# A change to a kernel

A Trainium2 kernel in raw Bass. Each change is traced through the code before it is run; then its result is given, and at the end why.

## The inputs

From the reference program:

~~~python
D_MODEL = 1024
BATCH = 1
SEQ = 512
DEPTH = 2
HEAD_DIM = 64
N_DIFF = 4
DIFF_V = 2 * HEAD_DIM
N_FOX = 8
N_SB = 8
N_BRANCH = 3
D_FF = 2816
Q_BLOCK = 128
EPS = 1e-6
SUBLN_EPS = 1e-5
A_QK = N_DIFF * 2 * HEAD_DIM
W_A = N_DIFF * DIFF_V
W_B = N_FOX * HEAD_DIM
W_C = N_SB * HEAD_DIM
IN_SIZES = (A_QK, A_QK, W_A, W_B, W_B, W_B, N_FOX, W_C, W_C, W_C, N_BRANCH * D_MODEL)
N_IN = 9 * 512 + N_FOX + N_BRANCH * D_MODEL
kernel_name = "hybrid_diff_fox_stickbreak_macaron"
_drawn_inputs = setup_inputs
def setup_inputs(seed: int = 0) -> dict:
    key = jax.random.key(seed)
    ks = jax.random.split(key, 24)
    f32 = jnp.float32
    def nrm(k, shape, fan_in):
        return jax.random.normal(k, shape, f32) * fan_in ** -0.5
    def gain(k, shape):
        return 1.0 + 0.05 * jax.random.normal(k, shape, f32)
    return {
        "x": jax.random.normal(ks[0], (BATCH, SEQ, D_MODEL), f32),
        "ffn1_norm": gain(ks[1], (DEPTH, D_MODEL)),
        "ffn1_w1": nrm(ks[2], (DEPTH, D_MODEL, D_FF), D_MODEL),
        "ffn1_w3": nrm(ks[3], (DEPTH, D_MODEL, D_FF), D_MODEL),
        "ffn1_w2": nrm(ks[4], (DEPTH, D_FF, D_MODEL), D_FF),
        "mix_norm": gain(ks[5], (DEPTH, D_MODEL)),
        "w_in": nrm(ks[6], (DEPTH, D_MODEL, N_IN), D_MODEL),
        "forget_bias": jax.random.uniform(ks[7], (DEPTH, N_FOX), f32, 1.0, 4.0),
        "diff_lq1": 0.1 * jax.random.normal(ks[8], (DEPTH, HEAD_DIM), f32),
        "diff_lk1": 0.1 * jax.random.normal(ks[9], (DEPTH, HEAD_DIM), f32),
        "diff_lq2": 0.1 * jax.random.normal(ks[10], (DEPTH, HEAD_DIM), f32),
        "diff_lk2": 0.1 * jax.random.normal(ks[11], (DEPTH, HEAD_DIM), f32),
        "diff_subln": gain(ks[12], (DEPTH, DIFF_V)),
        "proj_a": nrm(ks[13], (DEPTH, W_A, D_MODEL), W_A),
        "proj_b": nrm(ks[14], (DEPTH, W_B, D_MODEL), W_B),
        "proj_c": nrm(ks[15], (DEPTH, W_C, D_MODEL), W_C),
        "w_out": nrm(ks[16], (DEPTH, D_MODEL, D_MODEL), D_MODEL),
        "ffn2_norm": gain(ks[17], (DEPTH, D_MODEL)),
        "ffn2_w1": nrm(ks[18], (DEPTH, D_MODEL, D_FF), D_MODEL),
        "ffn2_w3": nrm(ks[19], (DEPTH, D_MODEL, D_FF), D_MODEL),
        "ffn2_w2": nrm(ks[20], (DEPTH, D_FF, D_MODEL), D_FF),
        "final_norm": gain(ks[21], (D_MODEL,)),
    }
def setup_inputs(seed=0):
    import zlib
    import numpy as np
    out = dict(_drawn_inputs(seed))
    spreads = {}
    factors = {'diff_lq1': 3.531, 'diff_lk2': 3.203}
    for name, (base, spread) in spreads.items():
        noise = np.random.default_rng([zlib.crc32(name.encode()), seed]).standard_normal(out[name].shape)
        drawn = base * np.exp(spread * noise) if base else spread * noise
        out[name] = __import__('jax').numpy.asarray(drawn.astype(out[name].dtype))
    for name, factor in factors.items():
        out[name] = (out[name] * factor).astype(out[name].dtype)
    return out
~~~

## The kernel

This version passes the check below. Parts that the changes do not touch are left out, as marked.

~~~python
from contextlib import ExitStack, contextmanager
import math
import numpy as np
import concourse.bass as bass
from concourse import mybir
F32 = mybir.dt.float32
F32R = mybir.dt.float32r
BF16 = mybir.dt.bfloat16
F16 = mybir.dt.float16
ACT = mybir.ActivationFunctionType
ALU = mybir.AluOpType
AX_X = mybir.AxisListType.X
P = 128
D_MODEL, SEQ, DEPTH, D_FF = 1024, 512, 2, 2816
HEAD = 64
N_DIFF, N_FOX, N_SB = 4, 8, 8
EPS, SUBLN_EPS = 1e-6, 1e-5
ND = D_MODEL // P
NF = D_FF // P
NQ = SEQ // P
NT = 4
SCALE = 1.0 / math.sqrt(HEAD)
LN_EXP = "natural_log_exp_and_others"
NEG = -1.0e30
UNIT = 8
# ... lines 26 to 31 left out
LAYER_UNITS = 2 * (FFN_A_UNITS + W2_UNITS * ND) + HEAD_UNITS * NT + TAIL_UNITS * ND // 2 + OUT_UNITS
# ... lines 33 to 47 left out
P_END = P_WF + DEPTH * ND * N_FOX
# ... lines 49 to 57 left out
class Counts:
# ... lines 59 to 69 left out
    def skip(self, sem, n=1):
        self.more[sem] += n
    def next(self, sem, n=1):
        self.more[sem] += n
        return self.value(sem)
    def peek(self, sem, n=1):
        return self.value(sem, n)
# ... lines 77 to 93 left out
def trunk(nc, x, stream, params, lambdas, const, const_r, const_b, out):
    ctx = ExitStack()
    with ctx:
        def sb(name, cols, dt=F32):
            return ctx.enter_context(nc.sbuf_tensor(name, [P, cols], dt))
        O_HI, O_LO = 0, 3 * NT * SEQ
# ... lines 100 to 113 left out
        rstd = sb("rstd", SEQ)
        area = sb("area", AREA, F32R)
        v_area = sb("v_area", V_COLS, F32R)
        scratch = sb("scratch", 8 * SEQ)
# ... lines 118 to 123 left out
        par = sb("par", P_END)
# ... lines 125 to 136 left out
            at = QK + (branch * 5 + hd) * SEQ
            return area[:, at:at + SEQ]
        def k_both(branch, hd):
            at = QK + (branch * 5 + 2 + hd) * SEQ
            return area[:, at:at + SEQ]
        def q_rest(branch):
            at = QK + (branch * 5 + 4) * SEQ
            return area[:, at:at + SEQ]
        bias_r = area[:, R_ROWS:R_ROWS + SEQ]
        def l_rows(slot):
            return area[:, L_ROWS + slot * SEQ:L_ROWS + (slot + 1) * SEQ]
        def val(branch, part):
            at = V_AT[branch] + part * (V_AT[branch + 1] - V_AT[branch]) // 2
            return v_area[:, at:at + (V_AT[branch + 1] - V_AT[branch]) // 2]
        def val_block(branch, head, part, j):
            at = j * P if branch == 0 else j * 3 * HEAD + head * HEAD
# ... lines 153 to 160 stand in the diff
        acc = tile(7)
        ps = ctx.enter_context(nc.psum_tensor("ps", [P, 8, SEQ], F32))
        AUX, OB, SB0 = 2, 3, 4
        def slot(w, k, b=0):
            return w[:, (k * UNIT + b) * P:(k * UNIT + b + 1) * P]
        def stick_bank(j):
            spare = P if j == NQ - 1 else 0
            return ps[:, SB0 + j, spare:spare + (NQ - j) * P]
        def sem(name):
            return ctx.enter_context(nc.semaphore(name))
        x_landed = [sem(f"x_landed{k}") for k in range(2)]
        small_landed = sem("small_landed")
        const_set = sem("const_set")
        landed = [sem(f"landed{k}") for k in range(SLOTS)]
        w_hi_set = sem("w_hi_set")
        w_set = sem("w_set")
        unit_done = sem("unit_done")
        vec_done = sem("vec_done")
# ... lines 179 to 186 left out
        rstd_set = sem("rstd_set")
# ... lines 188 to 200 left out
        staged = sem("staged")
        qk_hi_set = sem("qk_hi_set")
        qk_set = sem("qk_set")
# ... lines 204 to 207 left out
        score_set = sem("score_set")
        max_set = sem("max_set")
        exp_set = sem("exp_set")
        prob_set = sem("prob_set")
# ... lines 212 to 224 left out
        proj_mm = sem("proj_mm")
        tail_read = sem("tail_read")
        m_mid = sem("m_mid")
        m_hi_set = sem("m_hi_set")
        m_set = sem("m_set")
        y_set = sem("y_set")
        stored = sem("stored")
        block = ctx.enter_context(nc.Block())
        @block.sync
        def _(sp):
            half = ND * SEQ // 2
            sp.dma_start(par[:], params).then_inc(x_landed[0], 16)
            sp.dma_start(cst[:], const).then_inc(x_landed[0], 16)
            sp.dma_start(h[:, 0:half], x[:, 0:half]).then_inc(x_landed[0], 16)
            counts = Counts(sp, [w_set])
            def load(unit, k):
                sp.dma_start(w_raw[:, k * UNIT * P:(k + 1) * UNIT * P], stream[unit, :, :]).then_inc(landed[k], 16)
            load(0, 0)
            sp.dma_start(h[:, half:], x[:, half:]).then_inc(x_landed[1], 16)
            load(1, 1)
            load(2, 2)
            sp.dma_start(scratch[:, 0:ROUNDED * P], const_r).then_inc(small_landed, 16)
            sp.dma_start(scratch[:, 1024:1024 + 2 * SEQ], const_b).then_inc(small_landed, 16)
            sp.dma_start(scratch[:, 5 * SEQ:6 * SEQ], lambdas).then_inc(small_landed, 16)
            with counts.turns(0, N_UNITS // SLOTS) as i:
                for k in range(SLOTS):
                    sp.wait_ge(w_set, counts.next(w_set))
# ... lines 252 to 261 stand in the diff
        def _(pool):
            pool.memset(v_area[:].bitcast(F32), 0.0).then_inc(zeros_set, 1)
        @block.tensor
        def _(pe):
            c = Counts(pe, [w_set, u_set, acc_set, rstd_set, up_set, g_set, h_set, wf_set, staged,
                            rows_set, qk_set, v_set, exp_set, prob_set, pt_set, o_sq, o_rstd, o_set,
                            tail_read, m_set])
            def three(dst, hi, lo, x_hi, x_lo, start, stop, **kw):
                pe.matmul(dst, hi, x_hi, start=start, stop=False, **kw)
                pe.matmul(dst, hi, x_lo, start=False, stop=False, **kw)
                return pe.matmul(dst, lo, x_hi, start=False, stop=stop, **kw)
            def u(k):
                return u_hi[:, k * SEQ:(k + 1) * SEQ], u_lo[:, k * SEQ:(k + 1) * SEQ]
            def u_unit(bank, k, part=(0, UNIT), first=False):
                if part[0] == 0:
                    pe.wait_ge(w_set, c.next(w_set))
# ... lines 278 to 286 left out
            def ffn():
                pe.wait_ge(up_set, c.next(up_set))
                u_unit(0, 0, first=True).then_inc(unit_done, 1)
                sum_of_squares()
                u_unit(1, 1).then_inc(unit_done, 2)
                c.skip(w_set)
                with c.turns(0, NF // 3) as _i:
                    for f in range(3):
                        pe.wait_ge(up_set, c.next(up_set))
                        pair = (f + 1) % 3
                        u_unit(2 * pair, 2 * f % SLOTS).then_inc(unit_done, 1)
                        u_unit(2 * pair + 1, (2 * f + 1) % SLOTS).then_inc(unit_done, 1)
                pe.wait_ge(rstd_set, c.next(rstd_set))
                with c.turns(0, ND // 2) as _i:
                    for d in range(2):
                        pe.wait_ge(h_set, c.next(h_set))
                        for k in range(W2_UNITS):
                            pe.wait_ge(w_set, c.next(w_set))
                            for b in range(min(UNIT, NF - k * UNIT)):
                                f = k * UNIT + b
                                if f == 0:
                                    pe.wait_ge(g_set, c.peek(g_set, NF - 3))
                                elif f >= NF - 3:
                                    pe.wait_ge(g_set, c.peek(g_set, f + 1))
                                last = three(ps[:, 6 + d, :], slot(w_hi, k, b), slot(w_lo, k, b),
                                             g_hi(f), g_lo(f), start=f == 0, stop=f == NF - 1)
                            last.then_inc(unit_done, 1)
                c.skip(g_set, NF)
# ... lines 315 to 323 left out
            def scores(branch, hd, rows):
                a, q, k = half(hd), q_twice(branch, hd), k_both(branch, hd)
                for i in range(NQ):
# ... lines 327 to 331 left out
                    pe.matmul(ps[:, SB0 + i, m], ident_b, causal_b, start=False, stop=True).then_inc(score_set, 1)
            def turn_probs(buf):
                for i in range(NQ):
                    pe.wait_ge(prob_set, c.next(prob_set))
# ... lines 336 to 359 left out
            def stick_scores(hd):
                a, q, k = half(hd), q_twice(2, hd), k_both(2, hd)
                for j in range(NQ):
# ... lines 363 to 365 left out
                    pe.matmul(dst, k[a, m], q_rest(2)[a, SEQ - n:], start=False, stop=True).then_inc(score_set, 1)
# ... lines 367 to 378 left out
                pe.wait_ge(o_sq, c.next(o_sq))
                pe.matmul(ps[:, bank, :], ones, tile(7), start=True, stop=True).then_inc(o_ms, 1)
            def unit(k, first_block=0, end=UNIT, first=False):
                last = u_unit(k % 2, k % SLOTS, (first_block, end), first)
                if end == UNIT:
                    last.then_inc(unit_done, 1)
            def rest_of_tile(unit):
                pe.wait_ge(staged, c.next(staged, 2))
                unit(0, 0, 3)
                turn_values(0)
                unit(0, 3, 6)
                turn_probs(1)
                unit(0, 6)
                unit(1, 0, 1)
                weighted(1, 1, False, True)
# ... lines 394 to 404 stand in the diff
                    pe.wait_ge(staged, c.next(staged))
                    unit(2)
                    turn_probs(0)
                else:
                    unit(0, first=True)
                    sum_of_squares()
                    forget()
                    unit(1)
                    pe.wait_ge(staged, c.next(staged))
                    unit(2)
                pe.wait_ge(staged, c.next(staged))
                unit(3, 0, 4)
                if before:
                    weighted(0, 0, True, True)
                pe.wait_ge(qk_set, c.next(qk_set, 2))
                stick_scores(0)
                unit(3, 4, 5)
                if before:
                    diff_norm()
                unit(3, 5)
                pe.wait_ge(staged, c.next(staged))
                unit(4, 0, 3)
# ... lines 427 to 429 left out
                unit(4, 3, 5)
                stick_sums()
                unit(4, 5)
                pe.wait_ge(staged, c.next(staged))
                unit(5, 0, 2)
                weighted(2, 0, True, False)
                stick_scores(1)
                unit(5, 2)
                pe.wait_ge(staged, c.next(staged))
                unit(6, 0, 6)
                stick_sums()
                unit(6, 6)
                pe.wait_ge(staged, c.next(staged))
                unit(7, 0, 3)
                weighted(2, 1, False, True)
                pe.wait_ge(rows_set, c.next(rows_set))
                pe.wait_ge(qk_set, c.next(qk_set, 2))
                scores(1, 0, 0)
                turn_values(1)
                unit(7, 3)
                pe.wait_ge(staged, c.next(staged))
                unit(8, 0, 2)
                turn_probs(0)
                unit(8, 2)
# ... lines 454 to 456 left out
                c.skip(exp_set, 2 * NQ)
            def mixer():
                heads(False)
                with c.turns(1, NT) as _t:
                    heads(True)
                def gate(k, first_block=0, end=UNIT):
                    last = u_unit(k, k, (first_block, end))
                    if end == UNIT:
                        last.then_inc(unit_done, 1)
                rest_of_tile(gate)
                pe.wait_ge(v_set, c.peek(v_set))
# ... lines 468 to 473 left out
                c.skip(o_rstd)
                tail()
            def branch_products(k0, b0, banks, waits):
                for n, branch in enumerate(TAIL_ORDER):
                    if branch == 0:
                        pe.wait_ge(o_set, c.peek(o_set))
                    pe.wait_ge(tail_read, c.peek(tail_read, waits[n]))
                    for k in range(NT):
                        b = b0 + n * NT + k
# ... lines 483 to 485 left out
                        at = (branch * NT + k) * SEQ
                        last = three(ps[:, banks[n], :], slot(w_hi, s, b), slot(w_lo, s, b),
                                     area[:, O_HI + at:O_HI + at + SEQ], area[:, O_LO + at:O_LO + at + SEQ],
                                     start=k == 0, stop=k == NT - 1)
                        if b == UNIT - 1 or k == NT - 1:
                            last.then_inc(unit_done if b == UNIT - 1 else proj_mm, 1)
            def tail():
# ... lines 493 to 495 left out
                def gates(before):
                    for k in range(3):
                        pe.wait_ge(tail_read, c.peek(tail_read, before + k))
                        u_unit(k, k).then_inc(unit_done, 1)
                with c.turns(0, ND // 2 - 1) as _i:
# ... lines 501 to 503 left out
                    c.skip(tail_read, 12)
                products()
                gates(10)
                c.skip(tail_read, 12)
# ... lines 508 to 515 left out
                for d in range(2):
                    pe.wait_ge(h_set, c.next(h_set))
                    pe.wait_ge(tail_read, c.peek(tail_read, (2, 7)[d]))
                    pe.wait_ge(w_set, c.next(w_set))
                    out_blocks(d, range(UNIT - 1))
                for d in range(2):
                    out_blocks(d, (UNIT - 1,)).then_inc(unit_done, 1)
                for d in range(2, ND):
                    pe.wait_ge(h_set, c.next(h_set))
                    pe.wait_ge(w_set, c.next(w_set))
                    out_blocks(d, range(UNIT)).then_inc(unit_done, 1 if d < ND - 1 else 2)
                c.skip(w_set)
# ... lines 528 to 533 left out
        def times(gain):
            return par[:, bass.ds(gain, 1)]
# ... lines 536 to 542 left out
        def wf_source(layer, k):
            at = P_WF + layer * (ND * N_FOX) + k * N_FOX
            return par[:, bass.ds(at, N_FOX)].unsqueeze(1).broadcast_to([P, P // N_FOX, N_FOX])
# ... lines 546 to 557 left out
        def _(act):
            c = Counts(act, [*landed, unit_done, act_done, h_set, ms_set, gate_in, hid_set, forget_in,
                             staged, turned, score_set, max_set, probs_turned, sp_set, stick_set, o_mm, o_ms,
                             o_norm, tail_read, m_mid])
            def hi(dst, src):
                return act.activation(dst, src, ACT.Copy)
            def split(k, after=True):
                if after:
                    act.wait_ge(unit_done, c.next(unit_done))
                act.wait_ge(landed[k], c.next(landed[k], 16))
                hi(w_hi[:, k * UNIT * P:(k + 1) * UNIT * P], w_raw[:, k * UNIT * P:(k + 1) * UNIT * P]
                   ).then_inc(w_hi_set, 1)
# ... lines 570 to 576 left out
            def norm():
                act.preload_act_table_set(LN_EXP)
                act.wait_ge(ms_set, c.next(ms_set))
                act.activation(rstd[:], ps[:, 7, :], ACT.Ln, bias=cst[:, C_EPS:C_EPS + 1],
                               scale=1.0 / D_MODEL).then_inc(act_done, 1)
                act.wait_ge(act_done, c.next(act_done))
                act.activation(rstd[:], rstd[:], ACT.Exp, scale=-0.5).then_inc(rstd_set, 1)
            def hidden(at, k0, k1):
                split(k0)
                act.wait_ge(gate_in, c.next(gate_in))
                act.activation(tile(2), tile(0), ACT.Silu).then_inc(gate_out, 1)
                split(k1)
                act.wait_ge(hid_set, c.next(hid_set))
                hi(area[:, bass.ds(at, SEQ)], tile(3)).then_inc(g_hi_set, 1)
            def ffn(gain):
# ... lines 592 to 594 left out
                split(2)
# ... lines 596 to 598 left out
                with c.turns(0, ND // 2) as i:
                    for d in range(2):
                        for k in range(W2_UNITS):
                            split(k)
                        follow((i * 2 + d) * SEQ, gain + (i * 2 + d))
            def forget(layer):
# ... lines 605 to 609 left out
                split_qk(2, 0, 0)
# ... lines 611 to 618 left out
            def split_qk(branch, which, k):
                split(k % SLOTS)
                qk_hi(branch, which, k)
            def qk_hi(branch, which, k):
                act.wait_ge(staged, c.next(staged))
                for hd in range(2):
                    src = tile(k % 2)[half(hd), :]
                    if which == 0:
                        hi(q_twice(branch, hd)[half(1 - hd), :], src)
                        last = hi(q_twice(branch, hd)[half(hd), :], src)
                    else:
                        last = hi(k_both(branch, hd)[half(hd), :], src)
                last.then_inc(qk_hi_set, 1)
            def exps(buf):
                for i in range(NQ):
                    act.wait_ge(max_set, c.next(max_set))
                    act.activation(query_block(buf, i), ps[:, SB0 + i, 0:(i + 1) * P], ACT.Exp,
                                   bias=neg_max(buf, i), accum_out=total(buf, i)).then_inc(exp_set, 1)
# ... lines 637 to 640 left out
            def stick_logs():
                for step in range(NQ + 2):
                    if step < NQ:
                        act.wait_ge(score_set, c.next(score_set))
# ... lines 645 to 669 left out
                    for hd in range(2):
                        hi(half_val(branch, hd, 0), half_tile(hd)).then_inc(v_hi_set, 1)
            def output_hi(branch, t):
                at = (t + branch * NT) * SEQ + O_HI
                if branch == 0:
                    act.wait_ge(o_norm, c.next(o_norm))
                    hi(area[:, bass.ds(at, SEQ)], tile(7)).then_inc(o_hi_set, 1)
                else:
                    act.wait_ge(o_mm, c.next(o_mm))
                    hi(area[:, bass.ds(at, SEQ)], ps[:, OB, :]).then_inc(o_hi_set, 1)
            def output_square():
                act.wait_ge(o_mm, c.next(o_mm))
                act.activation(tile(7), ps[:, OB, :], ACT.Square).then_inc(o_sq, 1)
            def output_rstd(bank=AUX):
                act.wait_ge(o_ms, c.next(o_ms))
                act.activation(tile(7), ps[:, bank, :], ACT.Ln, bias=cst[:, C_EPS + 1:C_EPS + 2],
# ... lines 686 to 704 stand in the diff
                split(2)
                if before:
                    turned_hi()
                    output_square()
                stick_logs()
                if before:
                    output_rstd()
                softplus_hi()
                if before:
                    output_hi(0, t - 1)
# ... lines 715 to 724 stand in the diff
                split_qk(0, 0, 6)
                output_hi(2, t)
                c.skip(score_set, NQ)
                exps(0)
                values_hi(1)
                split_qk(0, 2, 7)
                turned_hi()
                c.skip(staged)
                split(2)
                c.skip(score_set, NQ)
                exps(1)
            def mixer(layer, gain):
                forget(layer)
# ... lines 738 to 747 stand in the diff
                    for k in range(3):
                        if splits:
                            split(k)
                        act.wait_ge(tail_read, c.next(tail_read))
                        act.activation(tile(1 + k), tile(6 * (k % 2)), ACT.Sigmoid).then_inc(gate_out, 1)
                def mixed_hi(at):
                    c.skip(tail_read, 3)
                    act.wait_ge(m_mid, c.next(m_mid))
                    hi(area[:, bass.ds(at, SEQ)], tile(4)).then_inc(m_hi_set, 1)
                def pair(at):
                    split(0)
                    mixed_hi(at + M_HI)
                    split(1)
                    split(2)
                    gates()
                    mixed_hi(at + (M_HI + SEQ))
                act.preload_act_table(ACT.Sigmoid)
                gates(splits=False)
                with c.turns(0, ND // 2 - 1) as i:
                    pair(i * (2 * SEQ))
                    gates()
                pair((ND - 2) * SEQ)
                for d in range(ND):
                    split(d % SLOTS)
                    follow(d * SEQ, gain + d)
                split(2)
            c.skip(h_set, 2)
            c.skip(tail_read, 9)
            for k in range(2):
# ... lines 777 to 783 stand in the diff
                    act.wait_ge(acc_set, d - 3)
                act.activation(first_square(d), h[:, d * SEQ:(d + 1) * SEQ], ACT.Square).then_inc(sq_set, 1)
            act.wait_ge(small_landed, 16 * 3)
            hi(cst_b[:], scratch[:, 0:IN_BF16 * P])
            hi(cst_r[:], scratch[:, IN_BF16 * P:ROUNDED * P]).then_inc(const_set, 1)
            act.wait_ge(lam_in, 1)
            act.activation(lam[:, 4:8], lam[:, 8:12], ACT.Exp).then_inc(lam_out, 1)
            act.wait_ge(zeros_set, 1)
            with c.turns(0, DEPTH) as layer:
                ffn(layer * (3 * ND) + (P_GAIN + ND))
                mixer(layer, layer * (3 * ND) + (P_GAIN + 2 * ND))
                ffn(layer * (3 * ND) + (P_GAIN + 3 * ND))
            norm()
        @block.vector
        def _(dve):
            c = Counts(dve, [w_hi_set, unit_done, vec_done, h_set, sq_set, acc_set, u_hi_set, rstd_set, gate_out,
                             gate_in, up_set, g_hi_set, wf_hi_set, forget_mm, forget_in, forget_out, qk_hi_set,
                             v_hi_set, score_set, exp_set, log_set, pt_hi_set, o_rstd, o_norm, o_hi_set,
                             proj_mm, tail_read, m_mid, m_hi_set, prob_set])
            def lo(dst, src, hi_part):
                return dve.tensor_tensor(dst, src, hi_part.bitcast(F32), ALU.subtract)
            def split(k):
                dve.wait_ge(w_hi_set, c.next(w_hi_set))
                at = slice(k * UNIT * P, (k + 1) * UNIT * P)
                lo(w_lo[:, at], w_raw[:, at], w_hi[:, at]).then_inc(w_set, 1)
            def u_part(at, gain):
                dve.wait_ge(u_hi_set, c.next(u_hi_set))
                dve.scalar_tensor_tensor(u_lo[:, bass.ds(at, SEQ)], h[:, bass.ds(at, SEQ)], times(gain),
                                         u_hi[:, bass.ds(at, SEQ)].bitcast(F32), ALU.mult, ALU.subtract
                                         ).then_inc(u_set, 1)
            def add_square(square):
                dve.wait_ge(sq_set, c.next(sq_set))
                dve.tensor_tensor(acc, acc, square, ALU.add).then_inc(acc_set, 1)
                dve.wait_ge(acc_set, c.next(acc_set))
            def update(at, bank, factor, gain):
                dve.scalar_tensor_tensor(h[:, bass.ds(at, SEQ)], ps[:, bank, :], factor,
                                         h[:, bass.ds(at, SEQ)], ALU.mult, ALU.add).then_inc(h_set, 1)
                dve.wait_ge(h_set, c.next(h_set))
                u_part(at, gain)
                add_square(SQ)
            def hidden(at, pair, k0, k1):
                a, b, e, v = tile(0), tile(1), tile(2), tile(3)
                dve.wait_ge(unit_done, c.next(unit_done))
                dve.tensor_tensor(a, ps[:, 2 * pair, :], rstd[:], ALU.mult).then_inc(gate_in, 1)
                c.skip(gate_in)
                split(k0)
                dve.wait_ge(unit_done, c.next(unit_done))
                dve.tensor_tensor(b, ps[:, 2 * pair + 1, :], rstd[:], ALU.mult).then_inc(up_set, 1)
# ... lines 832 to 834 left out
                split(k1)
                dve.wait_ge(g_hi_set, c.next(g_hi_set))
                lo(area[:, bass.ds(at + SEQ, SEQ)], v, area[:, bass.ds(at, SEQ)]).then_inc(g_set, 1)
            def ffn(gain):
                dve.wait_ge(rstd_set, c.next(rstd_set))
                hidden(0, 0, 0, 1)
                dve.wait_ge(unit_done, c.next(unit_done))
                split(2)
# ... lines 843 to 847 left out
                with c.turns(0, ND // 2) as i:
                    for d in range(2):
                        for k in range(W2_UNITS - 1):
                            dve.wait_ge(unit_done, c.next(unit_done))
                            split(k)
                        dve.wait_ge(unit_done, c.next(unit_done))
                        update((i * 2 + d) * SEQ, 6 + d, 0.5, gain + (i * 2 + d))
                        split(2)
            def forget(layer):
# ... lines 857 to 863 left out
                stage_qk(2, 0, 0)
# ... lines 865 to 869 left out
                dve.tensor_tensor(y, ps[:, AUX, :], rstd[:], ALU.mult).then_inc(vec_done, 1)
                dve.wait_ge(vec_done, c.next(vec_done))
                dve.tensor_scalar(y, y, par[:, bass.ds(layer + P_FB, 1)], None, ALU.add).then_inc(forget_in, 1)
                dve.wait_ge(forget_in, c.next(forget_in))
                dve.tensor_scalar(neg, y, -1.0, 0.0, ALU.mult, ALU.max).then_inc(vec_done, 1)
                dve.wait_ge(vec_done, c.next(vec_done))
                dve.wait_ge(forget_out, c.next(forget_out))
                dve.tensor_tensor_scan(run, soft, neg, 0.0, ALU.add, ALU.add).then_inc(forget_in, 1)
                dve.wait_ge(forget_in, c.next(forget_in))
                dve.wait_ge(forget_out, c.next(forget_out))
                run_hi = l_rows(1).bitcast(F32)
                lo(soft, run, l_rows(1)).then_inc(vec_done, 1)
                dve.wait_ge(vec_done, c.next(vec_done))
                def mask(k):
                    return cst[:, C_MASK + k:C_MASK + k + 1]
                dve.scalar_tensor_tensor(bias_l[:], run_hi, mask(0), base_l[:], ALU.mult, ALU.add).then_inc(vec_done, 1)
                dve.wait_ge(vec_done, c.next(vec_done))
                dve.scalar_tensor_tensor(bias_l[:], soft, mask(1), bias_l[:], ALU.mult, ALU.add).then_inc(vec_done, 1)
                dve.wait_ge(vec_done, c.next(vec_done))
                dve.scalar_tensor_tensor(neg, run_hi, mask(2), base_r[:], ALU.mult, ALU.add).then_inc(vec_done, 1)
                dve.wait_ge(vec_done, c.next(vec_done))
                dve.scalar_tensor_tensor(bias_r, soft, mask(3), neg, ALU.mult, ALU.add).then_inc(vec_done, 1)
                dve.wait_ge(vec_done, c.next(vec_done))
            def stage(k, scale):
                dve.wait_ge(unit_done, c.next(unit_done))
                dve.scalar_tensor_tensor(tile(k % 2), ps[:, k % 2, :], scale, rstd[:], ALU.mult, ALU.mult
                                         ).then_inc(staged, 1)
                split(k % SLOTS)
            def stage_qk(branch, which, k):
                stage(k, SCALE if which == 0 else 1.0)
                qk_lo(branch, which, k)
            def qk_lo(branch, which, k):
                dve.wait_ge(qk_hi_set, c.next(qk_hi_set))
                for hd in range(2):
                    src = tile(k % 2)[half(hd), :]
                    if which == 0:
                        last = lo(q_rest(branch)[half(hd), :], src, q_twice(branch, hd)[half(hd), :])
                    else:
                        last = lo(k_both(branch, hd)[half(1 - hd), :], src, k_both(branch, hd)[half(hd), :])
                last.then_inc(qk_set, 1)
            def rows(head, slot_):
                dve.tensor_scalar(l_rows(slot_), bias_l[:], cst[:, bass.ds(head + C_SEL, 1)], None, ALU.mult
                                  ).then_inc(rows_set, 1)
            def block_max(buf, i):
                dve.wait_ge(score_set, c.next(score_set))
                top = stat[:, 24 + i:25 + i]
                dve.reduce_max(top, ps[:, SB0 + i, 0:(i + 1) * P], AX_X).then_inc(vec_done, 1)
                dve.wait_ge(vec_done, c.next(vec_done))
                dve.tensor_scalar(neg_max(buf, i), top, -1.0, None, ALU.mult).then_inc(max_set, 1)
            def softmax(buf, done):
                for i in range(NQ + 1):
                    if i < NQ:
                        block_max(buf, i)
                    if i > 0:
                        dve.wait_ge(exp_set, c.next(exp_set))
                        dve.reciprocal(inverse(buf, i - 1), total(buf, i - 1)).then_inc(vec_done, 1)
                        dve.wait_ge(vec_done, c.next(vec_done))
                        q = query_block(buf, i - 1)
                        dve.tensor_scalar(q, q, inverse(buf, i - 1), None, ALU.mult).then_inc(done, 1)
                        c.skip(done)
            def difference(layer):
                dve.wait_ge(vec_done, c.peek(vec_done, 0))
                for i in range(NQ + 1):
                    if i < NQ:
                        block_max(1, i)
                    if i > 0:
# ... lines 936 to 941 left out
                        dve.scalar_tensor_tensor(query_block(0, i - 1), query_block(1, i - 1), inverse(1, i - 1),
                                                 query_block(0, i - 1), ALU.mult, ALU.add).then_inc(prob_set, 1)
# ... lines 944 to 947 left out
            def stick_softplus():
                c.skip(score_set, NQ)
# ... lines 950 to 964 left out
                    dve.wait_ge(v_hi_set, c.next(v_hi_set))
                    lo(val(0, 1), ps[:, AUX, :], val(0, 0)).then_inc(v_set, 1)
                else:
                    dve.wait_ge(v_hi_set, c.next(v_hi_set, 2))
                    for hd in range(2):
                        last = lo(half_val(branch, hd, 1), half_tile(hd), half_val(branch, hd, 0))
                    last.then_inc(v_set, 1)
            def output_lo(branch, t, layer):
                at = (t + branch * NT) * SEQ
                src = ps[:, OB, :]
                if branch == 0:
                    dve.wait_ge(o_rstd, c.next(o_rstd))
                    dve.scalar_tensor_tensor(tile(7), ps[:, OB, :], lam[:, bass.ds(layer + 2, 1)], tile(7),
                                             ALU.mult, ALU.mult).then_inc(o_norm, 1)
                    dve.wait_ge(o_norm, c.next(o_norm))
# ... lines 980 to 996 stand in the diff
                if before:
                    turned_lo()
                stick_softplus()
                if before:
                    output_lo(0, t - 1, layer)
# ... lines 1002 to 1010 stand in the diff
                stage_qk(0, 0, 6)
                output_lo(2, t, layer)
                softmax(0, prob_set)
                values_lo(1)
                rows(t * 2 + 1, 1)
                stage_qk(0, 2, 7)
                turned_lo()
# ... lines 1018 to 1026 stand in the diff
                        dve.wait_ge(unit_done, c.next(unit_done))
                    elif k == 2:
                        dve.wait_ge(gate_out, c.peek(gate_out))
                    dve.tensor_tensor(tile(6 * (k % 2)), ps[:, k, :], rstd[:], ALU.mult).then_inc(tail_read, 1)
                    c.skip(tail_read)
                    if splits:
                        split(k)
                dve.wait_ge(gate_out, c.next(gate_out, 3))
            def mix(banks, at, inside):
                m, part = tile(4), tile(5)
                for b in range(3):
                    if b in inside:
                        dve.wait_ge(proj_mm, c.next(proj_mm))
                    elif inside == (0, 2):
                        dve.wait_ge(unit_done, c.next(unit_done))
                    dve.tensor_tensor(part if b else m, tile(1 + b), ps[:, banks[b], :], ALU.mult
                                      ).then_inc(tail_read, 1)
                    dve.wait_ge(tail_read, c.next(tail_read))
                    if b:
                        done = m_mid if b == 2 else vec_done
                        dve.tensor_tensor(m, m, part, ALU.add).then_inc(done, 1)
                        dve.wait_ge(done, c.next(done))
                    if b == 1 and inside == (0, 2):
                        split(0)
                dve.wait_ge(m_hi_set, c.next(m_hi_set))
                lo(area[:, bass.ds(at + M_LO, SEQ)], m, area[:, bass.ds(at + M_HI, SEQ)]).then_inc(m_set, 1)
            def mixer(layer, gain):
                forget(layer)
# ... lines 1055 to 1061 stand in the diff
                def pair(at):
                    mix((5, 6, 3), at, (0, 2))
                    used(1)
                    used(2)
                    gates()
                    mix((7, 4, 5), at + SEQ, (1,))
                gates(splits=False)
                with c.turns(0, ND // 2 - 1) as i:
                    pair(i * (2 * SEQ))
                    gates()
                pair((ND - 2) * SEQ)
                dve.memset(acc, 0.0).then_inc(vec_done, 1)
                dve.wait_ge(vec_done, c.next(vec_done))
                for d in range(ND):
                    dve.wait_ge(unit_done, c.next(unit_done))
                    update(d * SEQ, 6 + d % 2, 1.0, gain + d)
                    split(d % SLOTS)
                dve.wait_ge(unit_done, c.next(unit_done))
                split(2)
            dve.sem_inc(up_set, 3)
            dve.sem_inc(h_set, 2)
            dve.sem_inc(o_set, 1)
            dve.sem_inc(tail_read, 9)
            c.skip(up_set, 3)
            c.skip(h_set, 2)
            c.skip(tail_read, 9)
            dve.memset(acc, 0.0).then_inc(vec_done, 1)
            dve.wait_ge(vec_done, c.next(vec_done))
            for k in range(2):
# ... lines 1091 to 1097 stand in the diff
            dve.wait_ge(small_landed, 16 * 3)
            n = DEPTH * 2
            pairs = tile(4)[:, 0:n * HEAD]
            dve.tensor_tensor(pairs, SQ[:, 0:n * HEAD], SQ[:, n * HEAD:2 * n * HEAD], ALU.mult).then_inc(vec_done, 1)
            dve.wait_ge(vec_done, c.next(vec_done))
            dve.reduce_sum(lam[:, 8:8 + n], pairs.rearrange("p (a b) -> p a b", b=HEAD), AX_X).then_inc(lam_in, 1)
            dve.wait_ge(lam_out, 1)
            for layer in range(DEPTH):
                e = 4 + 2 * layer
                dve.tensor_tensor(lam[:, layer:layer + 1], lam[:, e + 1:e + 2], lam[:, e:e + 1], ALU.subtract).then_inc(vec_done, 1)
                dve.wait_ge(vec_done, c.next(vec_done))
                dve.tensor_scalar(lam[:, layer:layer + 1], lam[:, layer:layer + 1], -lam_init(layer), None,
                                  ALU.add).then_inc(vec_done, 1)
                dve.wait_ge(vec_done, c.next(vec_done))
                dve.tensor_scalar(lam[:, 2 + layer:3 + layer], par[:, P_SUBLN + layer:P_SUBLN + layer + 1],
                                  1.0 - lam_init(layer), None, ALU.mult).then_inc(vec_done, 1)
                dve.wait_ge(vec_done, c.next(vec_done))
            dve.tensor_copy(base_l[:], scratch[:, 1024:1024 + SEQ])
            dve.tensor_copy(base_r[:], scratch[:, 1024 + SEQ:1024 + 2 * SEQ]).then_inc(const_set, 1)
            with c.turns(0, DEPTH) as layer:
                ffn(layer * (3 * ND) + (P_GAIN + ND))
                mixer(layer, layer * (3 * ND) + (P_GAIN + 2 * ND))
                ffn(layer * (3 * ND) + (P_GAIN + 3 * ND))
# ... lines 1121 to 1127 stand in the diff
    c = np.zeros((P, C_END), np.float32)
    c[:, C_IDENT:C_IDENT + P] = k == q
    c[:, C_STRICT01:C_STRICT01 + P] = k < q
    c[:, C_ONES:C_ONES + P] = 1
    row, group = np.arange(P) % 32, np.arange(P) // 32
    for head in range(N_FOX):
        c[:, C_SEL + head] = row == head
    for head in range(N_DIFF):
        c[:, C_SEL + N_FOX + head] = (row == N_FOX) * 2.0 ** (-8.0 * (head + 1) / N_DIFF)
    for g, sign in enumerate((-1, -1, 1, 1)):
        c[:, C_MASK + g] = sign * ((group == g) & (row < N_FOX))
    c[:, C_EPS], c[:, C_EPS + 1] = EPS, SUBLN_EPS
    r = np.zeros((P, ROUNDED * P), np.float32)
    def block(n):
        return r[:, n * P:(n + 1) * P]
    block(R_IDENT)[:] = k == q
# ... lines 1144 to 1155 left out
def weight_stream(a):
# ... lines 1157 to 1169 left out
    for n in range(DEPTH):
        parts += ffn(a["ffn1_w1"][n], a["ffn1_w3"][n], a["ffn1_w2"][n])
        w_in = a["w_in"][n]
        for t in range(NT):
# ... lines 1174 to 1176 left out
        proj = np.concatenate([a[f"proj_{'abc'[b]}"][n].reshape(NT, P, ND, P) for b in TAIL_ORDER], 0)
# ... lines 1178 to 1218 left out
~~~

## The check

Each version is built for the chip and then run in the instruction-level simulator with its race detector on. The run must end, and the outputs must be finite and agree with the reference within bounds. A version can fail by a data race, a semaphore race, a deadlock, NaN or inf, wrong values, a read of memory that it has not written, or a refusal by the build. The simulator fills memory that was never written with NaN and refuses most reads of bytes that still belong to an earlier tile.

## Change 1, to the kernel above

~~~diff
--- before.py
+++ after.py
@@ -153,8 +153,6 @@
             return val(branch, part)[:, at:at + P]
         def tile(k):
             return scratch[:, k * SEQ:(k + 1) * SEQ]
-        def y_tiles(d, n=1):
-            return scratch[:, d * SEQ:(d + n) * SEQ]
         def first_square(d):
             return (tile(4), tile(6), bias_l[:], rstd[:])[d % 4]
         prob = [scratch[:, 2 * SEQ:2 * SEQ + TRI], scratch[:, 2 * SEQ + TRI:2 * SEQ + 2 * TRI]]
@@ -252,10 +250,10 @@
                     sp.dma_start(w_raw[:, k * UNIT * P:(k + 1) * UNIT * P],
                                  stream[bass.ds(i * SLOTS + SLOTS + k, 1), :, :].rearrange("a p n -> p (a n)")
                                  ).then_inc(landed[k], 16)
-            for d in range(0, ND, 2):
-                sp.wait_ge(y_set, d + 2)
-                sp.dma_start(out[:, d * SEQ:(d + 2) * SEQ], y_tiles(d, 2)).then_inc(stored, 16)
-            sp.wait_ge(stored, 16 * ND // 2)
+            for d in range(ND):
+                sp.wait_ge(y_set, d + 1)
+                sp.dma_start(out[:, d * SEQ:(d + 1) * SEQ], tile(d)).then_inc(stored, 16)
+            sp.wait_ge(stored, 16 * ND)
             for k in range(SLOTS):
                 sp.wait_ge(landed[k], 16 * (N_UNITS // SLOTS + 1))
         @block.gpsimd
@@ -394,11 +392,11 @@
                 pe.wait_ge(rows_set, c.next(rows_set))
                 pe.wait_ge(qk_set, c.next(qk_set, 2))
                 scores(0, 0, 0)
-                unit(1, 1, 6)
+                unit(1, 1, 7)
                 pe.wait_ge(exp_set, c.next(exp_set, NQ))
                 scores(0, 1, 0)
                 c.skip(exp_set, NQ)
-                unit(1, 6)
+                unit(1, 7)
             def heads(before):
                 if before:
                     rest_of_tile(unit)
@@ -686,19 +684,23 @@
                                scale=1.0 / (2 * HEAD)).then_inc(act_done, 1)
                 act.wait_ge(act_done, c.next(act_done))
                 act.activation(tile(7), tile(7), ACT.Exp, scale=-0.5).then_inc(o_rstd, 1)
-            def rest_of_tile(t, first_unit, second_unit):
+            def rest_of_tile(t, project):
                 values_hi(0)
                 turned_hi()
-                first_unit()
+                split(0)
+                c.skip(score_set, NQ)
+                exps(0)
+                if project:
+                    qk_hi(2, 0, 0)
                 output_hi(1, t - 1)
                 c.skip(score_set, NQ)
-                exps(0)
-                c.skip(score_set, NQ)
                 exps(1)
-                second_unit()
+                split(1)
+                if project:
+                    qk_hi(2, 2, 1)
             def heads(t, before):
                 if before:
-                    rest_of_tile(t, lambda: split_qk(2, 0, 0), lambda: split_qk(2, 2, 1))
+                    rest_of_tile(t, project=True)
                 else:
                     split_qk(2, 2, 1)
                 c.skip(staged)
@@ -715,10 +717,11 @@
                 split(0)
                 values_hi(2)
                 stick_weights()
+                split(1)
                 qk_hi(1, 0, 3)
-                split_qk(1, 2, 4)
                 stick_logs()
                 softplus_hi()
+                qk_hi(1, 2, 4)
                 c.skip(staged)
                 split(2)
                 stick_weights()
@@ -738,10 +741,10 @@
                 heads(0, False)
                 with c.turns(1, NT) as t:
                     heads(t, True)
-                rest_of_tile(NT, lambda: split(0), lambda: split(1))
+                rest_of_tile(NT, project=False)
                 turned_hi()
+                output_square()
                 split(2)
-                output_square()
                 output_rstd(SB0)
                 output_hi(0, NT - 1)
                 def gates(splits=True):
@@ -777,7 +780,8 @@
                 act.wait_ge(x_landed[k], 16 * (3 - 2 * k))
                 for d in range(k * ND // 2, (k + 1) * ND // 2):
                     u_part(d * SEQ, P_GAIN + d)
-                split(k, after=False)
+                    if d % (ND // 2) == 1:
+                        split(k, after=False)
             split(2, after=False)
             for d in range(ND):
                 if d >= 4:
@@ -980,17 +984,28 @@
                     src = tile(7)
                 dve.wait_ge(o_hi_set, c.next(o_hi_set))
                 lo(area[:, bass.ds(at + O_LO, SEQ)], src, area[:, bass.ds(at + O_HI, SEQ)]).then_inc(o_set, 1)
-            def rest_of_tile(t, layer, first_unit, second_unit):
+            def used(k):
+                dve.wait_ge(unit_done, c.next(unit_done))
+                split(k)
+            def rest_of_tile(t, layer, project):
                 values_lo(0)
                 turned_lo()
-                first_unit()
+                if project:
+                    stage(0, SCALE)
+                else:
+                    used(0)
+                softmax(0, vec_done)
+                if project:
+                    qk_lo(2, 0, 0)
                 output_lo(1, t - 1, layer)
-                softmax(0, vec_done)
                 difference(layer)
-                second_unit()
+                if project:
+                    stage_qk(2, 2, 1)
+                else:
+                    used(1)
             def heads(t, layer, before):
                 if before:
-                    rest_of_tile(t, layer, lambda: stage_qk(2, 0, 0), lambda: stage_qk(2, 2, 1))
+                    rest_of_tile(t, layer, project=True)
                 else:
                     stage_qk(2, 2, 1)
                 stage(2, 1.0)
@@ -1002,9 +1017,10 @@
                 stage(3, SCALE)
                 values_lo(2)
                 stick_lo()
+                stage(4, 1.0)
                 qk_lo(1, 0, 3)
-                stage_qk(1, 2, 4)
                 stick_softplus()
+                qk_lo(1, 2, 4)
                 stage(5, 1.0)
                 rows(t * 2, 0)
                 stick_lo()
@@ -1018,9 +1034,6 @@
                 stage(8, 1.0)
                 softmax(1, prob_set)
                 rows(t + N_FOX, 0)
-            def used(k):
-                dve.wait_ge(unit_done, c.next(unit_done))
-                split(k)
             def gates(splits=True):
                 for k in range(3):
                     if splits:
@@ -1055,7 +1068,7 @@
                 heads(0, layer, False)
                 with c.turns(1, NT) as t:
                     heads(t, layer, True)
-                rest_of_tile(NT, layer, lambda: used(0), lambda: used(1))
+                rest_of_tile(NT, layer, project=False)
                 turned_lo()
                 used(2)
                 output_lo(0, NT - 1, layer)
@@ -1091,7 +1104,8 @@
                 dve.wait_ge(x_landed[k], 16 * (3 - 2 * k))
                 for d in range(k * ND // 2, (k + 1) * ND // 2):
                     u_part(d * SEQ, P_GAIN + d)
-                split(k)
+                    if d % (ND // 2) == 1:
+                        split(k)
             split(2)
             for d in range(ND):
                 add_square(first_square(d))
@@ -1121,7 +1135,7 @@
             dve.wait_ge(rstd_set, c.next(rstd_set))
             for d in range(ND):
                 g = P_GAIN + 3 * DEPTH * ND + d
-                dve.scalar_tensor_tensor(y_tiles(d), h[:, d * SEQ:(d + 1) * SEQ], par[:, g:g + 1], rstd[:],
+                dve.scalar_tensor_tensor(tile(d), h[:, d * SEQ:(d + 1) * SEQ], par[:, g:g + 1], rstd[:],
                                          ALU.mult, ALU.mult).then_inc(y_set, 1)
 def constants():
     k, q = np.arange(P)[:, None], np.arange(P)[None, :]
~~~

### Trace

1. Hunks in order.
 - `y_tiles` removed; `tile(d)` names the same slice of `scratch`.
 - SP store: eight one-tile DMAs on `y_set`/`stored`.
 - PE `rest_of_tile`: the cut of unit 1 moves from block 6 to block 7 (bank 1).
 - ACT `rest_of_tile`: `split(0)`, `exps(0)`, then `qk_hi(2, 0, 0)`, then `output_hi`; lambdas become `project`.
 - ACT `heads`: `split(1)` goes before `qk_hi(1, 0, 3)`; `qk_hi(1, 2, 4)` goes after `softplus_hi()`.
 - ACT mixer end: `output_square()` goes before `split(2)`.
 - ACT start: `split(k)` moves inside the u loop.
 - DVE: the mirror changes in `rest_of_tile`, `heads` and start; `used` moves up; final write goes to `tile(d)`.

2. Store. `tile(k)` is `scratch[:, k * SEQ:(k + 1) * SEQ]`, as `y_tiles(d)` was, and `scratch` has `8 * SEQ` columns, so d = 7 ends exactly at the edge. SP waits `y_set` 1, 2, …, 8; DVE increments once per d. Each DMA adds 16, and the only wait is for 16·8 = 128, which is exactly the sum. The Trainium skill warns that DMAs sharing a semaphore make intermediate counts meaningless; here only the full total is waited on. Closed.

3. Start loops. `d % (ND // 2) == 1` holds at d = 1 for k = 0 and d = 5 for k = 1: once per k. ACT runs u0, u1, split(0), u2, u3, then u4, u5, split(1), u6, u7, split(2). DVE has the same order, so `u_hi_set` and `w_hi_set` are matched in order. `load(0, 0)` and `load(1, 1)` depend on nothing that ACT does. Does DVE read `w_raw` too early? It waits `w_hi_set`, which follows ACT's wait on `landed[k]`. PE only sees `w_set` earlier relative to later `u_set` counts, and its product also needs the u parts. No cycle.

4. PE cut of unit 1. `unit(1, 0, 1)`, `unit(1, 1, 7)`, `unit(1, 7)` cover blocks 0, 1–6, 7. `u_unit` waits `w_set` only at `part[0] == 0`, so the count does not move. `end == UNIT` holds only in the last call, so one `unit_done`. `weighted` and `scores` in between use other banks than 1 as far as printed (`SB0 + i`, `OB`). Unit 1 is finished after `scores(0, 1, 0)`, which needs `exps(0)`; does anything before `exps(0)` need unit 1? ACT before it does only `values_hi`, `turned_hi`, `split(0)`; DVE does `values_lo`, `turned_lo`, `stage(0)`. All need unit 0 at most. Closed.

5. `rest_of_tile` with projection, as a cycle question. PE finishes unit 0 (`unit(0, 6)`), block 0 of unit 1, `weighted(1, 1, …)`, then `scores(0, 0, 0)`. DVE `stage(0)` waits unit 0, increments `staged`, and waits `w_hi_set` from ACT `split(0)`, which waits the same `unit_done`. Then `block_max(0, 0)` and `exps(0)` alternate through `max_set` and `exp_set`. After four exps PE issues `scores(0, 1, 0)`. ACT then runs `qk_hi(2, 0, 0)` on the already reached `staged`, and `output_hi(1)` on `o_mm`, raised before the scores. DVE runs `qk_lo`, `output_lo(1)` and `difference`. Every wait points to something issued earlier. Closed.

6. Does the staged Q in `tile(0)` survive the softmax? `prob` begins at `2 * SEQ`; `tile(0)` ends at column 512 and `tile(1)` at 1024. `stage(1)` writes `tile(1)`; the next writer of `tile(0)` is `stage(2)`, after `qk_lo(2, 0, 0)`, which waited for ACT's read through `qk_hi_set`. Safe.

7. `OB` is held longer. Formerly `output_hi(1)` came before `exps(0)`. The next writer of bank 3 is `weighted(0, 0, True, True)` in `heads`. PE must first pass `turn_probs(0)`, whose `prob_set` comes from `difference`, after `output_lo(1)` on DVE's in-order queue. Queue order alone is not completion; `output_lo` ends `.then_inc(o_set, 1)` and PE's counters include `o_set`, but the body of `weighted` is left out. ACT's read is closed on printed lines: DVE waits `o_hi_set` before the subtraction. For DVE's own read, four later `difference` blocks lie between, with reductions, waits and the `prob_set` chain; the same pair existed before with the same queue order, and the `weighted` wait itself does not move.

8. Could `exps(0)` overwrite probabilities that `weighted(1, 1)` still needs? ACT reaches it through `max_set`, which needs `score_set` of `scores(0, 0, 0)`. The Trainium skill states that matmuls start and complete in program order on TensorE, so `score_set` implies `weighted(1, 1)` is complete. `turn_probs` lies earlier still. Closed.

9. `difference` opens with `c.peek(vec_done, 0)`. `softmax(0, vec_done)` skips its four increments, so the peek waits for all of them. `qk_lo` and `output_lo(1)` add no printed `vec_done`. The value is unchanged; the guard on `query_block(0, …)` still holds.

10. Counts of `staged` on ACT: units 0, 1 waited, 2 skipped, 3, 4 waited, 5 skipped, 6, 7 waited, 8 skipped. The moves keep the sequence 0–8. With `project=False` neither engine stages. `score_set` skips stay at NQ before each `exps`. `o_mm` order stays 1, 0, 2.

11. Units 3 and 4. DVE: `stage(3)` fills `tile(1)`, `values_lo(2)`, `stick_lo`, `stage(4)` fills `tile(0)`, `qk_lo(1, 0, 3)`, `stick_softplus`, `qk_lo(1, 2, 4)`, `stage(5)` fills `tile(1)`. ACT: `stick_weights`, `split(1)`, `qk_hi` 3, `stick_logs`, `softplus_hi`, `qk_hi` 4. Can `stage(4)` hang? PE raises unit 4 after `stick_sums()`, and `stick_lo` depends on what follows those sums. PE's next `qk_set` wait is before `scores(1, 0, 0)`, after `stick_scores(1)` and `weighted(2, 1)`, so delaying `qk_lo` 4 behind the second softplus starves nothing. `stage(5)` reuses `tile(1)` after `qk_lo` 3; `stage(6)` reuses `tile(0)` after `qk_lo` 4.

12. Is `tile(0)` clobbered by the stick work it now spans? The bodies are left out, but `stage(2)` already leaves V in `tile(0)` across the first `stick_softplus`: PE turns it only after its wait for that `staged`, before unit 4. So the first pass already crosses those calls with `tile(0)` live.

13. Mixer end. `output_square` waits `o_mm`; `split(2)` waits gate 2's `unit_done`. DVE `used(2)` needs `split(2)` and comes before `output_lo(0)`, which waits `o_rstd` from a later ACT line. PE's `weighted(0, …)` needs `turned_lo`, issued before `used(2)`, and no weights. Either PE order runs. `used` is defined before its uses, and `pair` still sees it.

14. Weighing: no wait points backwards; outside the store, no count shifts and no operand changes shape or engine. The riskiest new access is the late read of `OB` in `output_hi(1)`/`output_lo(1)`, closed by `o_hi_set` and the `o_set` increment, with `weighted` unseen. Next is the longer life of `tile(0)`, closed by `qk_hi_set`. The forecast is a pass.

Verdict before the run: it passes the check (chance of passing: 88 in 100).

### Result

The version failed with a data race.

~~~text
RaceCondition: Single-core race (core 0)
WRITE(scratch) without proper synchronization with prior op READ(scratch) which is DVE instruction #278, but this WRITE is only synchronized with DVE instructions through #277.
Prior Instruction I-7417 : DVE TensorTensor wait:S[qk_hi_set]>=R[DVE_tmp_7414] out=[dt.float32r@area_set+1572352:[[24320, 64], [1, 512]]] in=[dt.float32@scratch_set:[[4096, 64], [1, 512]], dt.float32@area_set+15872:[[24320, 64], [1, 512]]] op=AluOpType.subtract 
Current Instruction I-7447 : DVE TensorScalarPtr wait:S[unit_done]>=R[DVE_tmp_7444] out=[dt.float32@scratch_set:[[4096, 128], [1, 512]]] in=[dt.float32@ps_set:[[4096, 128], [1, 512]], 0.125, dt.float32@rstd_set:[[512, 128], [1, 512]]] op0=AluOpType.mult reverse0=False op1=AluOpType.mult reverse1=False apply_transpose=False is_tensor_scalar_addr=False is_scalar_tensor_tensor=True is_tensor_tensor_scan=False negate_second_output=False  update:S[staged]++1
~~~

## Trying a fix

The message sets DVE #278, I-7417, against I-7447; DVE is covered only through #277. The subtraction writes partition 64, column 15872 (1572352 = 64·24320 + 15872), from `scratch` column 0: the first `lo` of `qk_lo(1, 2, 4)`, reading `tile(0)`. The write, scaled 0.125, is `stage(6)` into `tile(0)`. Moving `qk_lo(1, 2, 4)` behind `stick_softplus()` set it off. Step 11 took queue order for completion: `stage(6)` waits unit 6, but PE's last `staged` wait before it covers only `stage(4)`, and PE waits for that `qk_set` after unit 6. A repair must order both subtractions before `stage(6)`. Hoisting PE's wait before `unit(6, 6)` does so without new counts, as unit 3 already covers `qk_lo` 0 and 1. The delayed `qk_lo(2, 0, 0)` is covered by the later `vec_done` waits.

~~~diff
--- before.py
+++ after.py
@@ -437,4 +437,5 @@
                 unit(6, 0, 6)
                 stick_sums()
+                pe.wait_ge(qk_set, c.next(qk_set, 2))
                 unit(6, 6)
                 pe.wait_ge(staged, c.next(staged))
@@ -442,5 +443,4 @@
                 weighted(2, 1, False, True)
                 pe.wait_ge(rows_set, c.next(rows_set))
-                pe.wait_ge(qk_set, c.next(qk_set, 2))
                 scores(1, 0, 0)
                 turn_values(1)
~~~

Unit 6 now finishes after PE has counted `qk_lo` 3 and 4, so its `unit_done` carries both reads to `stage(6)`. The wait is moved, not added, and no other `qk_set` use lies between, so counts hold. `qk_lo(1, 2, 4)` needs `stage(4)` and the second softplus, nothing from the end of unit 6, so no cycle is expected. The remaining risk is a later fault in the loop over `t`, which the first tile's failure hid. Chance of passing: 86 in 100.

The patched version passed the check.

The run confirms that ordering both subtractions of `qk_lo(1, 2, 4)` before unit 6 ends removes the race, and that the moved wait brings neither a deadlock nor a second fault in the loop over `t`; the patched version was not run on a chip. That no other `qk_set` use lies between, and that `qk_lo(1, 2, 4)` needs nothing from the end of unit 6, rest in part on left-out bodies (`weighted`, `stick_softplus`, `softplus_hi`); the pass agrees with both. The patch cures the reported race and keeps every move of the change. It gives up one overlap: blocks 6 and 7 of unit 6 can no longer start on PE before `qk_lo(1, 2, 4)` is done.

## Why change 1 failed

The rule comes from the message: order on one DVE queue is not synchronization; between the read and the next writer there must be a wait that covers the read's completion, or an explicit drain. In the passing original, `stage_qk(1, 2, 4)` stood before `stick_softplus()`, so the chain through PE's second `stick_sums()` to unit 6 likely covered the read (both bodies are left out).

On a chip (not run) probably only the checker objects. The Trainium skill calls the VectorE queue strict FIFO, and on its VectorE page one intervening op removed the measured read-after-write hazard; several stand here.

The trace in hindsight. Step 11 went wrong: "`stage(6)` reuses `tile(0)` after `qk_lo` 4." Step 7 had already written "Queue order alone is not completion". Step 11 even held the deciding fact, that PE's next `qk_set` wait is before `scores(1, 0, 0)`, but used it only to exclude a hang. Followed on, it shows `unit(6, 6)` raising `unit_done` before that wait. The `Counts` list of DVE also lacks `qk_set`, and the message, with its "only synchronized with DVE instructions through #277", shows that no other wait before `stage(6)` covered these reads.

Step 6 closed the reuse by `stage(2)` with the same weak reason, since `qk_hi_set` covers ACT's read, not DVE's. There the edge is DVE's own `vec_done` wait in `block_max`, which `difference` runs between `qk_lo(2, 0, 0)` and `stage(2)`; `turn_probs(0)` comes only after unit 2 on PE. Step 14 therefore named the wrong semaphore for the longer life of `tile(0)`: at `stage(2)` another edge closes it, and at `stage(6)` nothing did.

To carry over. When a read on one engine is moved past other work, find the semaphore chain that carries its completion to the next writer of the same buffer, even a writer on the same engine. If the chain leaves from an instruction before the moved read, it no longer covers it.
